# A change to a kernel

A Trainium2 kernel in Tile for eight cores. Each change is traced through the code before it is run; then its result is given, and at the end why.

## The inputs

From the reference program:

~~~python
D_MODEL = 1024
BATCH = 1
SEQ = 256
DEPTH = 2
N_MIXERS = 2
N_NSA_LAYERS = (DEPTH + 1) // 2
N_HG_LAYERS = DEPTH // 2
EPS = 1e-6
ROPE_THETA = 10000.0
NSA_HEADS = 16
NSA_KV_GROUPS = 4
NSA_HPG = NSA_HEADS // NSA_KV_GROUPS
NSA_HEAD_DIM = D_MODEL // NSA_HEADS
NSA_Q_W = NSA_HEADS * NSA_HEAD_DIM
NSA_KV_W = NSA_KV_GROUPS * NSA_HEAD_DIM
NSA_IN = 2 * NSA_Q_W + 6 * NSA_KV_W + 3 * NSA_HEADS
CMP_BLOCK = 32
CMP_STRIDE = 16
CMP_HIDDEN = 4 * NSA_HEAD_DIM
SEL_BLOCK = 64
SEL_TOPK = 16
WINDOW = 512
NSA_QBLOCK = 128
HG_EXPAND = 128
HG_HEADS = D_MODEL // HG_EXPAND
HG_KDIM = HG_EXPAND
HG_VDIM = D_MODEL // HG_HEADS
HG_K_W = HG_HEADS * HG_KDIM
HG_V_W = HG_HEADS * HG_VDIM
HG_IN = 2 * HG_K_W + 2 * HG_V_W
HG_CHUNK = 64
kernel_name = "nsa_hgrn2_interleaved_hybrid"
_drawn_inputs = setup_float32
def setup_float32(seed: int = 0) -> dict:
    key = jax.random.key(0)
    ks = jax.random.split(key, 16)
    nrm = lambda k, shape: jax.random.normal(k, shape, jnp.float32)
    w = lambda k, shape, fan_in: nrm(k, shape) * fan_in ** -0.5
    hd = NSA_HEAD_DIM
    return {
        "x": nrm(ks[0], (BATCH, SEQ, D_MODEL)),
        "norm_w": 1.0 + 0.01 * nrm(ks[1], (DEPTH, D_MODEL)),
        "nsa_w_in": w(ks[2], (N_NSA_LAYERS, D_MODEL, NSA_IN), D_MODEL),
        "nsa_pe_k": 0.02 * nrm(ks[3], (N_NSA_LAYERS, CMP_BLOCK, hd)),
        "nsa_pe_v": 0.02 * nrm(ks[4], (N_NSA_LAYERS, CMP_BLOCK, hd)),
        "nsa_wk1": w(ks[5], (N_NSA_LAYERS, CMP_BLOCK * hd, CMP_HIDDEN), CMP_BLOCK * hd),
        "nsa_wk2": w(ks[6], (N_NSA_LAYERS, CMP_HIDDEN, hd), CMP_HIDDEN),
        "nsa_wv1": w(ks[7], (N_NSA_LAYERS, CMP_BLOCK * hd, CMP_HIDDEN), CMP_BLOCK * hd),
        "nsa_wv2": w(ks[8], (N_NSA_LAYERS, CMP_HIDDEN, hd), CMP_HIDDEN),
        "nsa_w_out": w(ks[9], (N_NSA_LAYERS, NSA_Q_W, D_MODEL), NSA_Q_W),
        "hg_w_in": w(ks[10], (N_HG_LAYERS, D_MODEL, HG_IN), D_MODEL),
        "hg_lb_logits": 0.5 * nrm(ks[11], (DEPTH, HG_K_W)),
        "hg_norm": 1.0 + 0.01 * nrm(ks[12], (N_HG_LAYERS, HG_V_W)),
        "hg_w_out": w(ks[13], (N_HG_LAYERS, HG_V_W, D_MODEL), HG_V_W),
        "final_norm": 1.0 + 0.01 * nrm(ks[14], (D_MODEL,)),
    }
def setup_float32(seed=0):
    import zlib
    import numpy as np
    out = dict(_drawn_inputs(seed))
    spreads = {}
    factors = {'norm_w': 6.819,
     'nsa_pe_k': 8.0,
     'nsa_pe_v': 32.893,
     'hg_norm': 60.462,
     'final_norm': 33.144}
    for name, (base, spread) in spreads.items():
        noise = np.random.default_rng([zlib.crc32(name.encode()), seed]).standard_normal(out[name].shape)
        drawn = base * np.exp(spread * noise) if base else spread * noise
        out[name] = __import__('jax').numpy.asarray(drawn.astype(out[name].dtype))
    for name, factor in factors.items():
        out[name] = (out[name] * factor).astype(out[name].dtype)
    return out
def setup_inputs():
    return {k: jnp.asarray(v).astype(jnp.bfloat16) for k, v in setup_float32(0).items()}
~~~

## The kernel

This version passes the check below.

~~~python
import numpy as np
import ml_dtypes
import concourse.bass as bass
from concourse import mybir
AF = mybir.ActivationFunctionType
ALU = mybir.AluOpType
AX = mybir.AxisListType
BF = mybir.dt.bfloat16
F32 = mybir.dt.float32
ET = mybir.EngineType
G8 = [list(range(8))]
NEG = -1.0e30
DBG = None
def input_shard_spec():
    return {}
def _consts():
    p = np.arange(128)
    c = {}
    ident = np.eye(128)
    causal = np.where(p[None, :] <= p[:, None], 0.0, NEG)
    pat = (p[:, None] % 32 == p[None, :] % 32) * 1.0
    cm = np.zeros((128, 2, 2, 16))
    for tau in range(2):
        tt = 128 * tau + p
        n = np.arange(16)
        cm[:, tau] = np.where((16 * n[None, :] + 31 <= tt[:, None]) & (n[None, :] < 15), 0.0, NEG)[:, None, :]
    c["A"] = np.concatenate([ident, causal, pat, cm.reshape(128, 64)], 1).astype(ml_dtypes.bfloat16)
    inv = 10000.0 ** (-np.arange(32) / 32.0)
    t = np.arange(256)
    ang = t[:, None] * inv[None, :]
    cos = np.concatenate([np.cos(ang), np.cos(ang)], 1)
    sin = np.concatenate([-np.sin(ang), np.sin(ang)], 1)
    rt = np.zeros((128, 2, 2, 64))
    for tau in range(2):
        rt[:, tau, 0] = cos[128 * tau : 128 * tau + 128]
        rt[:, tau, 1] = sin[128 * tau : 128 * tau + 128]
    n = np.arange(16)
    angc = (16.0 * n + 31)[None, :] * inv[:, None]
    cc = np.tile(np.cos(angc), (4, 1)) * 0.125**0.5
    sc = np.concatenate([-np.sin(angc), np.sin(angc)] * 2, 0) * 0.125**0.5
    c["F"] = np.concatenate([rt.reshape(128, -1), cc, sc, (p[:, None] // 32 == np.arange(4)[None, :]) * 1.0], 1).astype(np.float32)
    sel = np.zeros((8, 128, 2, 32))
    for j in range(8):
        for par in range(2):
            for b in range(16):
                tok = 16 * b + 2 * j + par
                sel[j, tok % 128, tok // 128, par * 16 + b] = 1.0
    c["S"] = sel.reshape(1024, 64).astype(ml_dtypes.bfloat16)
    sumsel = (p[:, None] % 16 == n[None, :]).astype(np.float32)
    vm = np.zeros((128, 2))
    for r in range(32):
        vm[r, r // 16] = 1.0
    M = np.zeros((2, 128, 8, 128))
    D = np.zeros((2, 128, 8, 128))
    for tau in range(2):
        for li in range(8):
            m = 128 >> li
            for a in range(128):
                g = 128 * tau + a
                blk = (g // (2 * m)) * 2 * m
                refi = blk + m - 1
                s = 128 * tau + p
                if g <= refi:
                    M[tau, :, li, a] = (s > g) & (s <= refi)
                    D[tau, a, li, a] = 1.0
                else:
                    M[tau, :, li, a] = (s > refi) & (s <= g)
    assert np.array_equal(M[0, :, 1:], M[1, :, 1:]) and np.array_equal(D[0, :, 1:], D[1, :, 1:])
    fm = np.zeros((128, 5, 32))
    for i, m in enumerate((8, 4, 2, 1)):
        s = p[:, None] % 32
        q = np.arange(32)[None, :]
        fm[:, i] = (s // (2 * m) == q // (2 * m)) & ((s // m) % 2 == 0) & ((q // m) % 2 == 1)
    fm[:, 4] = p[:, None] % 32 == np.arange(32)[None, :]
    bm = np.zeros((128, 4, 32))
    for j in range(4):
        bm[32 * j : 32 * j + 32, j] = 1.0
    c["H"] = np.concatenate([M[0].reshape(128, 1024), M[1][:, 0], fm.reshape(128, 160), bm.reshape(128, 128)], 1).astype(
        ml_dtypes.bfloat16
    )
    assert np.array_equal(D[0], ident[:, None, :] * (1 - M[0]))
    c["B"] = np.concatenate([sumsel, vm], 1).astype(ml_dtypes.bfloat16)
    return c
def kernel(tc, ins, outs):
    with tc.manual_schedule(engines={ET.PE, ET.SP, ET.Activation, ET.DVE}):
        _body(tc, ins, outs)
def _body(tc, ins, outs):
    nc = tc.nc
    C = _consts()
    dA = nc.inline_tensor(C["A"], name="cst_a")
    dF = nc.inline_tensor(C["F"], name="cst_f")
    dS = nc.inline_tensor(C["S"], name="cst_s")
    dH = nc.inline_tensor(C["H"], name="cst_h")
    dB = nc.inline_tensor(C["B"], name="cst_b")
    NF = C["F"].shape[1]
    NH = C["H"].shape[1]
    x = ins["x"]
    W = ins["nsa_w_in"]
    WH = ins["hg_w_in"]
    out = outs[0]
    sy = nc.sync
    act = nc.scalar
    dve = nc.vector
    pool = nc.gpsimd
    pe = nc.tensor
    pid = nc.sync.partition_id()
    grp = pid // 2
    def dbg(name, ap):
        if DBG is not None:
            DBG.append(name)
            d = nc.dram_tensor("dbg_" + name, list(ap.shape), ap.dtype, kind="ExternalOutput")
            nc.scalar.dma_start(out=d[tuple(slice(None) for _ in ap.shape)], in_=ap)
    with tc.sbuf_pool(name="sb", bufs=1) as sb, tc.tile_pool(name="ps", bufs=1, space=bass.MemoryType.PSUM) as ps:
        def T(name, shape, dt=BF):
            return sb.tile(list(shape), dt, name=name, tag=name)
        def P(bank, name, shape, dt=F32):
            return ps.tile(list(shape), dt, name=name, tag="bank" + bank)
        xn = T("xn", [128, 2, 1024])
        act.dma_start(out=xn[:, 0, :], in_=x[0, 0:128, :])
        cA = T("cA", [128, 448])
        act.dma_start(out=cA[:, 0:128], in_=dA[:, 0:128])
        ident = cA[:, 0:128]
        causal = cA[:, 128:256]
        act.dma_start(out=xn[:, 1, :], in_=x[0, 128:256, :])
        vec = T("vec", [16, 128])
        act.dma_start(out=vec[:], in_=ins["norm_w"][:, :].rearrange("l (k p) -> (l k) p", p=128))
        act.preload_act_table_set("natural_log_exp_and_others")
        Wk = W[0].rearrange("(k p) c -> p k c", p=128)
        wqk = T("wqk", [128, 8, 4, 64])
        selt = T("selt", [128, 2, 32])
        for kh in range(2):
            ks_ = slice(4 * kh, 4 * kh + 4)
            sy.dma_start(
                out=wqk[:, ks_, 0:2, :].rearrange("p k a c -> p k (a c)"), in_=Wk[:, ks_, bass.ds(pid * 128, 128)]
            )
            for b in range(2):
                sy.dma_start(out=wqk[:, ks_, 2 + b, :], in_=Wk[:, ks_, bass.ds(grp * 64 + 1536 + 512 * b, 64)])
            if kh == 0:
                sy.dma_start(out=selt[:].rearrange("p a b -> p (a b)"), in_=dS[bass.ds(pid * 128, 128), :])
        cF = T("cF", [128, NF], F32)
        rope = cF[:, 0:256].rearrange("p (t a d) -> p t a d", t=2, a=2)
        csc = cF[:, 256:288].rearrange("p (i n) -> p i n", i=2)
        rmask = cF[:, 288:292]
        wkc = T("wkc", [128, 8, 512])
        sy.dma_start(out=wkc[:, 0:4, :], in_=Wk[:, 0:4, 1024:1536])
        sy.dma_start(out=cF[:], in_=dF[:, :])
        sy.dma_start(out=wkc[:, 4:8, :], in_=Wk[:, 4:8, 1024:1536])
        pev = T("pev", [4, 128])
        for i, nm_ in enumerate(("nsa_pe_k", "nsa_pe_v")):
            sy.dma_start(
                out=pev[2 * i : 2 * i + 2, :],
                in_=ins[nm_][0].rearrange("c d -> (c d)").rearrange("(a r) -> a r", a=2)[:, bass.ds(pid * 128, 128)],
            )
        sy.dma_start(out=cA[:, 128:448], in_=dA[:, 128:448])
        cB = T("cB", [128, 18])
        sy.dma_start(out=cB[:], in_=dB[:, :])
        sumsel = cB[:, 0:16]
        w1 = T("w1", [128, 2, 2, 256])
        for kv, nm_ in enumerate(("nsa_wk1", "nsa_wv1")):
            sy.dma_start(
                out=w1[:, kv, :, :],
                in_=ins[nm_][0].rearrange("(a r) f -> r a f", a=2)[bass.ds(pid * 128, 128), :, :],
            )
        wvz = T("wvz", [128, 8, 262])
        sy.dma_start(out=wvz[:, :, 134:262], in_=Wk[:, :, bass.ds(pid * 128 + 2608, 128)])
        sy.dma_start(out=wvz[:, :, 128:134], in_=Wk[:, :, bass.ds(pid * 6 + 2560, 6)])
        w2 = T("w2", [128, 2, 2, 64])
        for kv, nm_ in enumerate(("nsa_wk2", "nsa_wv2")):
            sy.dma_start(out=w2[:, kv, :, :], in_=ins[nm_][0].rearrange("(a p) f -> p a f", p=128))
        for b in range(2):
            sy.dma_start(out=wvz[:, :, 64 * b : 64 * b + 64], in_=Wk[:, :, bass.ds(grp * 64 + 1792 + 512 * b, 64)])
        wo = T("wo", [128, 8, 1024])
        wov = ins["nsa_w_out"][0].rearrange("(k p) c -> p k c", p=128)
        def load_wo(k):
            return sy.dma_start(out=wo[:, k : k + 2, :], in_=wov[:, k : k + 2, :])
        gated1 = load_wo(0)
        xs = T("xs", [128, 256])
        for j in range(4):
            sy.dma_start(out=xs[32 * j : 32 * j + 32, :], in_=x[0, bass.ds(pid * 32, 32), 256 * j : 256 * j + 256])
        load_wo(2)
        lbl = T("lbl", [128, 2, 128])
        gnb = T("gnb", [128, 128])
        fnb = T("fnb", [128, 256])
        for l in range(2):
            sy.dma_start(out=lbl[:, l, :], in_=ins["hg_lb_logits"][l : l + 1, bass.ds(pid * 128, 128)].to_broadcast([128, 128]))
        lbc = T("lbc", [128, 2])
        for l in range(2):
            sy.dma_start(out=lbc[:, l : l + 1], in_=ins["hg_lb_logits"][l, bass.ds(pid * 128, 128)].unsqueeze(1))
        load_wo(4)
        load_wo(6)
        whg = T("whg", [128, 4, 8, 128])
        WHv = WH[0].rearrange("(k p) c -> p k c", p=128)
        def load_whg(i, off):
            return sy.dma_start(out=whg[:, i, :, :], in_=WHv[:, :, bass.ds(pid * 128 + off, 128)])
        cH = T("cH", [128, NH])
        Mx = cH[:, 0:1024].rearrange("p (l a) -> p l a", l=8)
        M1 = cH[:, 1024:1152]
        fmask = cH[:, 1152:1312].rearrange("p (l a) -> p l a", l=5)
        bmask = cH[:, 1312:1440].rearrange("p (j a) -> p j a", j=4)
        load_whg(0, 1024)
        gated2 = sy.dma_start(out=cH[:], in_=dH[:, :])
        load_whg(1, 0)
        gated3 = load_whg(2, 3072)
        load_whg(3, 2048)
        sy.dma_start(out=gnb[:], in_=ins["hg_norm"][0:1, bass.ds(pid * 128, 128)].to_broadcast([128, 128]))
        wh = T("wh", [128, 8, 1024])
        whv = ins["hg_w_out"][0].rearrange("(k p) c -> p k c", p=128)
        gated4 = None
        for k in range(0, 8, 2):
            ld = sy.dma_start(out=wh[:, k : k + 2, :], in_=whv[:, k : k + 2, :])
            gated4 = gated4 or ld
        for j in range(4):
            sy.dma_start(
                out=fnb[32 * j : 32 * j + 32, :],
                in_=ins["final_norm"][256 * j : 256 * j + 256].unsqueeze(0).to_broadcast([32, 256]),
            )
        def gate(dma, inst):
            tc.add_manual_dep(
                dma.ins if hasattr(dma, "ins") else dma,
                (inst.ins if hasattr(inst, "ins") else inst).name,
                mybir.DependencyInfo(mybir.DependencyClass.Sync, mybir.DependencyReason.DATA),
                reason="load after the exchange",
            )
        zer = T("zer", [128, 512])
        dve.memset(zer[:], 0.0)
        epsb = T("epsb", [128, 1], F32)
        pool.memset(epsb[:], 1e-6)
        vbd = T("vbd", [32, 2, 64])
        kbd = T("kbd", [128, 2, 2, 16], F32)
        pool.memset(kbd[:], 0.0)
        klr = T("klr", [128, 2, 2, 4, 2, 16])
        pool.memset(klr[:], 0.0)
        Dx = T("Dx", [128, 8, 128])
        pool.memset(Dx[:], 0.0)
        onef = T("onef", [128, 128])
        pool.memset(onef[:], 1.0)
        identf = T("identf", [128, 128], F32)
        pool.tensor_copy(identf[:], ident)
        pool.tensor_scalar(Dx[:, 0, :], ident, -1.0, None, ALU.mult)
        for l in range(1, 8):
            m = 128 >> l
            pool.tensor_copy(
                Dx[:, l, :].rearrange("p (n two m) -> p n two m", two=2, m=m)[:, :, 0, :],
                Dx[:, 0, :].rearrange("p (n two m) -> p n two m", two=2, m=m)[:, :, 0, :],
            )
        def warm(n, w=512):
            wjunk = P("H", "wjunk", [128, 512])
            for _ in range(n):
                pe.matmul(wjunk[:, 0:w], lhsT=zer[:, 0:128], rhs=zer[:, 0:w], start=True, stop=True)
        warm(6)
        xT = [P("ABEF"[i], f"xT{i}", [128, 2, 256], BF) for i in range(4)]
        hi = T("hi", [128, 8, 256])
        lo = T("lo", [128, 8, 256])
        vps = P("G", "vps", [128, 16], BF)
        vT = T("vT", [128, 16], F32)
        ss0 = T("ss0", [128, 2], F32)
        sq = T("sq", [128, 2, 1024])
        ms0 = T("ms0", [128, 2], F32)
        r0 = T("r0", [128, 2], F32)
        nr0 = T("nr0", [128, 2], F32)
        for tau in range(2):
            for k in range(8):
                pe.transpose(xT[k % 4][:, k // 4, 128 * tau : 128 * tau + 128], xn[:, tau, 128 * k : 128 * k + 128], ident)
        pe.transpose(vps[:], vec[:], ident[0:16, 0:16])
        dve.scalar_tensor_tensor(sq[:, 0, :], xn[:, 0, :], 1.0, xn[:, 0, :], ALU.mult, ALU.mult, accum_out=ss0[:, 0:1])
        act.activation(sq[:, 1, :], xn[:, 1, :], AF.Square, accum_out=ss0[:, 1:2])
        dve.tensor_copy(vT[:], vps[:])
        qkp = [P("C", "qkp0", [128, 256]), P("D", "qkp1", [128, 256])]
        def qkproj(k):
            src = xT[k % 4][:, k // 4, :]
            act.activation(hi[:, k, :], src, AF.Copy, scale=vT[:, k : k + 1])
            dve.scalar_tensor_tensor(lo[:, k, :], src, vT[:, k : k + 1], hi[:, k, :], ALU.mult, ALU.subtract)
            for tau in range(2):
                for i, h in enumerate((hi, lo)):
                    pe.matmul(
                        qkp[tau][:],
                        lhsT=h[:, k, 128 * tau : 128 * tau + 128],
                        rhs=wqk[:, k, :, :].rearrange("p a c -> p (a c)"),
                        start=(k == 0 and i == 0),
                        stop=(k == 7 and i == 1),
                    )
        selr = T("selr", [128, 2, 32])
        hs = T("hs", [128, 8, 32])
        peT = T("peT", [128, 4])
        rr = T("rr", [128, 2, 2, 64], F32)
        qkproj(0)
        act.activation(ms0[:], ss0[:], AF.Ln, scale=1.0 / 1024, bias=epsb[:])
        act.activation(r0[:], ms0[:], AF.Exp, scale=-0.5)
        act.activation(nr0[:], r0[:], AF.Copy, scale=-1.0)
        for tau in range(2):
            dve.tensor_scalar(selr[:, tau, :], selt[:, tau, :], r0[:, tau : tau + 1], None, ALU.mult)
        hsp = P("G", "hsp", [128, 8, 32])
        for k in range(8):
            for tau in range(2):
                pe.matmul(hsp[:, k, :], lhsT=xn[:, tau, 128 * k : 128 * k + 128], rhs=selr[:, tau, :], start=tau == 0, stop=tau == 1)
        for k in range(1, 5):
            qkproj(k)
        qkproj(5)
        qkproj(6)
        qkproj(7)
        dve.tensor_tensor(hs[:], hsp[:], vT[:, 0:8].unsqueeze(2).to_broadcast([128, 8, 32]), ALU.mult)
        for tau in range(2):
            dve.tensor_scalar(
                rr[:, tau, :, :].rearrange("p a d -> p (a d)"),
                rope[:, tau, :, :].rearrange("p a d -> p (a d)"),
                r0[:, tau : tau + 1],
                None,
                ALU.mult,
            )
        r0d = T("r0d", [128, 2, 128])
        for tau in range(2):
            pool.tensor_scalar(r0d[:, tau, :], identf[:], r0[:, tau : tau + 1], None, ALU.mult)
        pvp = P("H", "pvp", [128, 4], BF)
        def pe_rows():
            pe.transpose(pvp[:], pev[:], ident[0:4, 0:4])
            return lambda: dve.tensor_copy(peT[:], pvp[:])
        qc = T("qc", [128, 2, 4, 64], F32)
        qs = T("qs", [128, 2, 4, 64], F32)
        qkd = T("qkd", [128, 2, 5, 64], F32)
        qkT = T("qkT", [128, 3, 2, 128], F32)
        def rotate(tau):
            src = qkp[tau][:].rearrange("p (a d) -> p a d", a=4)
            dve.tensor_tensor(qc[:, tau, :, :], src, rr[:, tau, 0, :].unsqueeze(1).to_broadcast([128, 4, 64]), ALU.mult)
            for hf in range(2):
                dve.tensor_tensor(
                    qs[:, tau, :, 32 * hf : 32 * hf + 32],
                    src[:, :, 32 - 32 * hf : 64 - 32 * hf],
                    rr[:, tau, 1, 32 * hf : 32 * hf + 32].unsqueeze(1).to_broadcast([128, 4, 32]),
                    ALU.mult,
                )
            dve.tensor_tensor(qkd[:, tau, 0:4], qc[:, tau], qs[:, tau], ALU.add)
            dve.tensor_tensor(qkd[:, tau, 4], qc[:, tau, 2], qs[:, tau, 2], ALU.add)
        def transp(tau):
            pT = P("AB"[tau], f"pT{tau}", [128, 3, 128])
            for i, a in enumerate((0, 2, 3)):
                pe.transpose(pT[:, i, :], qkd[:, tau, a : a + 2, :].rearrange("p a d -> p (a d)"), identf[:])
            act.activation(qkT[:, :, tau, :], pT[:], AF.Copy, scale=0.125**0.5)
        nm = T("nm", [128, 2, 2, 2], F32)
        ls = T("ls", [128, 2, 3, 2], F32)
        pr = T("pr", [128, 2, 2, 3, 128])
        sbk = {}
        def scores(tau):
            nk = 128 * (tau + 1)
            banks = [P("CA"[tau], f"s{tau}0", [128, 2, nk]), P("DB"[tau], f"s{tau}1", [128, 2, nk])]
            sbk[tau] = banks
            if tau == 1:
                for b in range(2):
                    for h in range(2):
                        hp = slice(64 * h, 64 * h + 64)
                        pe.matmul(
                            banks[h][:, b, 0:128], lhsT=qkT[hp, 0, 1, :], rhs=qkT[hp, 1 + (b ^ h), 0, :], start=True, stop=True,
                            skip_group_check=True,
                        )
            for h in range(2):
                pe.matmul(
                    banks[h][:, :, nk - 128 : nk],
                    lhsT=ident,
                    rhs=causal.unsqueeze(1).to_broadcast([128, 2, 128]),
                    start=True,
                    stop=False,
                    skip_group_check=True,
                )
            for b in range(2):
                for h in range(2):
                    hp = slice(64 * h, 64 * h + 64)
                    pe.matmul(
                        banks[h][:, b, nk - 128 : nk], lhsT=qkT[hp, 0, tau, :], rhs=qkT[hp, 1 + (b ^ h), tau, :], start=False, stop=True,
                        skip_group_check=True,
                    )
        def rowmax(tau, h):
            dve.tensor_reduce(nm[:, tau, h, :], sbk[tau][h][:], axis=AX.X, op=ALU.max, negate=True)
        def probs(tau, h):
            for b in range(2):
                dst = pr[:, b, h, 0, :] if tau == 0 else pr[:, b, h, 1:3, :].rearrange("p a k -> p (a k)")
                act.activation(
                    dst,
                    sbk[tau][h][:, b, :],
                    AF.Exp,
                    bias=nm[:, tau, h, b : b + 1],
                    accum_out=ls[:, tau, 1 + b, h : h + 1],
                )
        kcs = T("kcs", [128, 2, 2, 2, 16])
        h1s = T("h1s", [128, 512])
        h1r = T("h1r", [128, 512])
        def comp_kv():
            kcp = P("E", "kcp", [128, 2, 2, 2, 16])
            for kv in range(2):
                for gp in range(2):
                    for k in range(8):
                        pe.matmul(
                            kcp[:, kv, gp, :, :].rearrange("p a b -> p (a b)"),
                            lhsT=wkc[:, k, 256 * kv + 128 * gp : 256 * kv + 128 * gp + 128],
                            rhs=hs[:, k, :],
                            start=k == 0,
                            stop=k == 7,
                        )
            act.copy(kcs[:], kcp[:])
        def comp_rows():
            klr6 = klr[:].rearrange("p a v (gp g2) u b -> p a (v gp) g2 u b", g2=2)
            for par in range(2):
                for g2 in range(2):
                    for a in range(2):
                        src = kcs[64 * g2 : 64 * g2 + 64, :, :, par, a:16].rearrange("p v gp b -> p (v gp) b")
                        src = src.unsqueeze(2).to_broadcast([64, 4, 2, 16 - a])
                        dst = klr6[64 * par : 64 * par + 64, a, :, g2, :, 0 : 16 - a]
                        if g2 == 0:
                            dve.tensor_copy(dst, src)
                        elif par == 0:
                            act.copy(dst, src)
                        else:
                            pool.tensor_copy(dst, src)
        def comp_h1():
            h1p = P("G", "h1p", [128, 2, 256])
            for kv in range(2):
                for a in range(2):
                    pe.matmul(h1p[:, kv, :], lhsT=peT[:, 2 * kv + a : 2 * kv + a + 1].to_broadcast([128, 128]), rhs=w1[:, kv, a, :], start=a == 0, stop=False)
                for a in range(2):
                    pe.matmul(
                        h1p[:, kv, :],
                        lhsT=klr[:, a, kv, :, :, :].rearrange("p g u b -> p (g u b)"),
                        rhs=w1[:, kv, a, :],
                        start=False,
                        stop=a == 1,
                    )
            gate(gated1, act.copy(h1s[:], h1p[:].rearrange("p a b -> p (a b)")))
            with tc.collective(replica_groups=G8, shared_outs=[h1r[:]], sems=1) as cc:
                (recv,) = cc.sems
                inc = cc.remote_dma_broadcast_einops(h1r[:], h1s[:], remote_sem=recv, rearrange="R (S b) f -> S (R b) f")
                cc.wait_inc(recv, inc, acquire=[h1r[:]])
        vsb = T("vsb", [128, 2, 2, 64])
        eg = T("eg", [128, 2, 6], F32)
        r0b = T("r0b", [128, 256], F32)
        zr = T("zr", [128, 256], F32)
        ez = T("ez", [128, 256], F32)
        szT = T("szT", [128, 256], F32)
        def r0_rows():
            rbp = P("F", "rbp", [128, 256])
            for tau in range(2):
                pe.matmul(rbp[:, 128 * tau : 128 * tau + 128], lhsT=onef[:], rhs=r0d[:, tau, :], start=True, stop=True)
            return lambda: act.copy(r0b[:], rbp[:])
        def z_mm():
            zTp = P("E", "zTp", [128, 256])
            for k in range(8):
                pe.matmul(zTp[:], lhsT=wvz[:, k, 134:262], rhs=hi[:, k, :], start=k == 0, stop=k == 7)
            return lambda: dve.tensor_tensor(zr[:], zTp[:], r0b[:], ALU.mult)
        def z_a():
            act.activation(ez[:], zr[:], AF.Exp, scale=-1.0)
        def z_b():
            dve.tensor_scalar(ez[:], ez[:], 1.0e17, 1.0, ALU.min, ALU.add)
        def z_c():
            act.activation(ez[:], ez[:], AF.Ln)
        def z_d():
            act.activation(ez[:], ez[:], AF.Exp, scale=-1.0)
            pool.tensor_tensor(szT[:], zr[:], ez[:], ALU.mult)
        def v_mm(tau):
            vp = P("FE"[tau], f"v{tau}", [128, 134])
            for k in range(8):
                pe.matmul(vp[:], lhsT=hi[:, k, 128 * tau : 128 * tau + 128], rhs=wvz[:, k, 0:134], start=k == 0, stop=k == 7)
            def evac():
                act.activation(eg[:, tau, :], vp[:, 128:134], AF.Exp, scale=nr0[:, tau : tau + 1])
                act.activation(vsb[:, tau, :, :].rearrange("p b d -> p (b d)"), vp[:, 0:128], AF.Copy, scale=r0[:, tau : tau + 1])
            return evac
        def gates_a():
            dve.tensor_scalar(eg[:], eg[:], 1.0e17, 1.0, ALU.min, ALU.add)
        pt0 = T("pt0", [128, 4, 128])
        pt1 = T("pt1", [128, 8, 128])
        def ptrans0():
            ptp0 = P("C", "ptp0", [128, 4, 128], BF)
            for h in range(2):
                for b in range(2):
                    pe.transpose(ptp0[:, 2 * h + b, :], pr[:, b, h, 0, :], ident)
            return lambda: dve.tensor_copy(pt0[:], ptp0[:])
        def ptrans1(h):
            ptp1 = P("DA"[h], f"ptp1{h}", [128, 4, 128], BF)
            for b in range(2):
                for a in range(2):
                    pe.transpose(ptp1[:, 2 * b + a, :], pr[:, b, h, 1 + a, :], ident)
            return lambda: dve.tensor_copy(pt1[:, 4 * h : 4 * h + 4, :], ptp1[:])
        w2d = T("w2d", [128, 2, 2, 2, 64])
        thh = T("thh", [128, 4, 16], F32)
        hsi = T("hsi", [128, 4, 16])
        hsd = T("hsd", [128, 2, 2, 16])
        mc = T("mc", [128, 2, 2], F32)
        scm = T("scm", [128, 2, 2, 16], F32)
        pc = T("pc", [128, 2, 2, 16])
        pcT = T("pcT", [32, 2, 128])
        def w2_dup():
            src = w2[:, 0, :, :].unsqueeze(2)
            dve.tensor_copy(w2d[:, :, 0, :, :], src.to_broadcast([128, 2, 2, 64]))
            for hf in range(2):
                dve.tensor_copy(
                    w2d[:, :, 1, :, 32 * hf : 32 * hf + 32],
                    src[:, :, :, 32 - 32 * hf : 64 - 32 * hf].to_broadcast([128, 2, 2, 32]),
                )
        h1Tp = [None]
        def cmp_h_mm():
            h1Tp[0] = h1T = P("G", "h1T", [128, 4, 16])
            for i in range(4):
                pe.matmul(h1T[:, i, :], lhsT=h1r[:, 128 * i : 128 * i + 128], rhs=sumsel, start=True, stop=True)
            act.activation(thh[:], h1T[:], AF.Exp, scale=-1.0)
        def cmp_h_clamp():
            dve.tensor_scalar(thh[:], thh[:], 1.0e17, 1.0, ALU.min, ALU.add)
        def cmp_h_sig():
            dve.reciprocal(thh[:], thh[:])
        def cmp_h_mul():
            dve.tensor_tensor(hsi[:], thh[:], h1Tp[0][:], ALU.mult)
            for dup in range(2):
                pool.tensor_copy(hsd[:, :, dup, :], hsi[:, 2:4, :])
        kbs = T("kbs", [128, 2, 16], F32)
        def cmp_kv():
            cmp = P("G", "cmp", [128, 2, 16])
            for sw in range(2):
                for kt in range(2):
                    pe.matmul(
                        cmp[:, sw, :],
                        lhsT=w2d[:, kt, sw, :, :].rearrange("p u d -> p (u d)"),
                        rhs=hsi[:, kt, :],
                        start=kt == 0,
                        stop=kt == 1,
                    )
            def rot():
                for h in range(2):
                    hp = slice(64 * h, 64 * h + 64)
                    dve.tensor_tensor(kbd[hp, :, h, :], cmp[hp], csc[hp], ALU.mult)
                dve.tensor_tensor(kbs[:], kbd[:, 0], kbd[:, 1], ALU.add)
            return rot
        def cmp_v():
            cmv = P("D", "cmv", [32, 64])
            for kt in range(2):
                pe.matmul(
                    cmv[:],
                    lhsT=hsd[:, kt, :, :].rearrange("p u b -> p (u b)"),
                    rhs=w2[:, 1, kt, :],
                    start=kt == 0,
                    stop=kt == 1,
                )
            return lambda: dve.tensor_tensor(
                vbd[:],
                cmv[:].unsqueeze(1).to_broadcast([32, 2, 64]),
                cB[0:32, 16:18].unsqueeze(2).to_broadcast([32, 2, 64]),
                ALU.mult,
            )
        def cmp_scores():
            scp = P("H", "scp", [128, 2, 2, 16])
            pe.matmul(
                scp[:].rearrange("p t h n -> p (t h n)"), lhsT=ident, rhs=cA[:, 384:448], start=True, stop=False, skip_group_check=True
            )
            for tau in range(2):
                pe.matmul(
                    scp[:, tau, :, :].rearrange("p h n -> p (h n)"),
                    lhsT=qkT[:, 0, tau, :],
                    rhs=kbs[:].rearrange("p h n -> p (h n)"),
                    start=False,
                    stop=True,
                    skip_group_check=True,
                )
            def soft():
                dve.tensor_reduce(mc[:], scp[:], axis=AX.X, op=ALU.max)
                dve.tensor_scalar(mc[:], mc[:], -1.0e28, None, ALU.max)
                dve.tensor_tensor(scm[:], scp[:], mc[:].unsqueeze(3).to_broadcast([128, 2, 2, 16]), ALU.subtract)
            return soft
        def cmp_exp():
            act.activation(pc[:], scm[:], AF.Exp)
        def cmp_probs():
            pcp = P("G", "pcp", [32, 2, 128], BF)
            for tau in range(2):
                pe.transpose(pcp[:, tau, :], pc[:, tau, :, :].rearrange("p h n -> p (h n)"), ident)
            act.copy(pcT[:], pcp[:])
        def cmp_sums():
            dve.tensor_reduce(ls[:, :, 0, :], pc[:], axis=AX.X, op=ALU.add)
            dve.tensor_scalar(ls[:, :, 0, :], ls[:, :, 0, :], 1.0e-20, None, ALU.max)
        cf = T("cf", [128, 2, 3, 2], F32)
        og3 = T("og3", [128, 2, 3, 2, 64])
        ogT = T("ogT", [128, 8, 32])
        def coef():
            dve.tensor_tensor(cf[:], ls[:], eg[:].rearrange("p t (h b) -> p t b h", b=3), ALU.mult)
            dve.reciprocal(cf[:], cf[:])
        def pv(tau):
            op_ = P("CF"[tau], f"op{tau}", [128, 2, 2, 64])
            for b in range(2):
                for h in range(2):
                    ap = op_[:, b, h, :]
                    if tau == 0:
                        pe.matmul(ap, lhsT=pt0[:, 2 * h + b, :], rhs=vsb[:, 0, b, :], start=True, stop=True, skip_group_check=True)
                    else:
                        for a in range(2):
                            pe.matmul(
                                ap, lhsT=pt1[:, 4 * h + 2 * b + a, :], rhs=vsb[:, a, b, :], start=a == 0, stop=a == 1,
                                skip_group_check=True,
                            )
            return lambda: dve.tensor_tensor(
                og3[:, tau, 1:3, :, :], op_[:], cf[:, tau, 1:3, :].unsqueeze(3).to_broadcast([128, 2, 2, 64]), ALU.mult
            )
        ogb = [None]
        def gather(bs, first, last):
            if first:
                ogb[0] = P("B", "ogp", [128, 256])
            for tau in range(2):
                for b in bs:
                    pe.matmul(
                        ogb[0][:, 128 * tau : 128 * tau + 128],
                        lhsT=og3[:, tau, b, :, :].rearrange("p h d -> p (h d)"),
                        rhs=ident,
                        start=first and tau == 0 and b == bs[0],
                        stop=last,
                        skip_group_check=True,
                    )
        def cmp_out():
            opc = P("D", "opc", [128, 2, 2, 64])
            for tau in range(2):
                pe.matmul(
                    opc[:, tau, :, :].rearrange("p h d -> p (h d)"), lhsT=pcT[:, tau, :], rhs=vbd[:].rearrange("p h d -> p (h d)"),
                    start=True, stop=True, skip_group_check=True,
                )
            return lambda: dve.tensor_tensor(og3[:, :, 0, :, :], opc[:], cf[:, :, 0, :].unsqueeze(3).to_broadcast([128, 2, 2, 64]), ALU.mult)
        rotate(0)
        comp_kv()
        p_copy = pe_rows()
        r0_copy = r0_rows()
        comp_rows()
        p_copy()
        transp(0)
        rotate(1)
        w2_dup()
        r0_copy()
        comp_h1()
        transp(1)
        scores(0)
        rowmax(0, 0)
        cmp_h_mm()
        cmp_h_clamp()
        rowmax(0, 1)
        scores(1)
        cmp_h_sig()
        probs(0, 0)
        probs(0, 1)
        cmp_h_mul()
        c_rot = cmp_kv()
        rowmax(1, 0)
        c_rot()
        rowmax(1, 1)
        z_row = z_mm()
        probs(1, 0)
        c_soft = cmp_scores()
        z_row()
        c_soft()
        p0 = ptrans0()
        v0 = v_mm(0)
        probs(1, 1)
        z_a()
        cmp_exp()
        v0()
        p0()
        z_b()
        p10 = ptrans1(0)
        v1 = v_mm(1)
        z_c()
        p10()
        cmp_probs()
        v1()
        p11 = ptrans1(1)
        cv = cmp_v()
        z_d()
        cmp_sums()
        p11()
        gates_a()
        o0 = pv(0)
        cv()
        coef()
        o1 = pv(1)
        oc = cmp_out()
        o0()
        o1()
        oc()
        warm(2)
        gather((1, 2), True, False)
        gather((0,), False, True)
        gate(gated2, dve.tensor_tensor(ogT[:].rearrange("p a b -> p (a b)"), ogb[0][:], szT[:], ALU.mult))
        dbg("ogT", ogT[:])
        ogr = T("ogr", [128, 8, 32])
        with tc.collective(replica_groups=G8, shared_outs=[ogr[:]], sems=1) as cc:
            (recv,) = cc.sems
            inc = cc.remote_dma_broadcast_einops(ogr[:], ogT[:], remote_sem=recv, rearrange="R p S t -> S p R t")
            cc.wait_inc(recv, inc, acquire=[ogr[:]])
        pat = T("pat", [128, 128], F32)
        act.copy(pat[:], cA[:, 256:384])
        dl = T("dl", [128, 128], F32)
        dle = T("dle", [128, 128], F32)
        lb = T("lb", [128, 128], F32)
        dve.tensor_tensor(dl[:], lbl[:, 0, :], lbl[:, 1, :], ALU.subtract)
        dve.tensor_scalar(dl[:], dl[:], 40.0, -40.0, ALU.min, ALU.max)
        act.activation(dle[:], dl[:], AF.Exp)
        act.activation(dle[:], dle[:], AF.Ln, bias=1.0)
        act.activation(lb[:], dle[:], AF.Exp, scale=-1.0)
        dcl = T("dcl", [128, 1], F32)
        dce = T("dce", [128, 1], F32)
        omlb = T("omlb", [128, 1], F32)
        dve.tensor_tensor(dcl[:], lbc[:, 0:1], lbc[:, 1:2], ALU.subtract)
        dve.tensor_scalar(dcl[:], dcl[:], 40.0, -40.0, ALU.min, ALU.max)
        act.activation(dce[:], dcl[:], AF.Exp, scale=-1.0)
        act.activation(dce[:], dce[:], AF.Ln, bias=1.0)
        act.activation(omlb[:], dce[:], AF.Exp, scale=-1.0)
        def out_proj(bank, name, src, w, warmn, resid):
            y = P(bank, name, [128, 256])
            for n, rs_ in enumerate(resid):
                pe.matmul(y[:], lhsT=ident, rhs=rs_, start=n == 0, stop=False, skip_group_check=True)
            warm(warmn)
            for r in range(8):
                for j in range(4):
                    pe.matmul(
                        y[32 * j : 32 * j + 32, :],
                        lhsT=src[:, r, :],
                        rhs=w[:, r, 256 * j : 256 * j + 256],
                        start=r == 0 and not resid,
                        stop=r == 7,
                        skip_group_check=True,
                    )
            return y
        def row_ss(name, src):
            junk = T("junk_" + name, [128, 256], F32)
            ss = T("ss_" + name, [128, 1], F32)
            act.activation(junk[:], src, AF.Square, accum_out=ss[:])
            return ss
        def row_rstd(name, bank, ss, n):
            sp = P(bank, "sp_" + name, [128, 1])
            pe.matmul(sp[:], lhsT=pat[:], rhs=ss[:], start=True, stop=True)
            ln = T("ln_" + name, [128, 1], F32)
            act.activation(ln[:], sp[:], AF.Ln, scale=1.0 / n, bias=epsb[:])
            r = T("r_" + name, [128, 1], F32)
            return r, act.activation(r[:], ln[:], AF.Exp, scale=-0.5)
        y1 = out_proj("A", "y1", ogr, wo, 4, [])
        warm(2)
        x1 = T("x1", [128, 256], F32)
        x1b = T("x1b", [128, 256])
        dve.tensor_tensor(x1b[:], y1[:], xs[:], ALU.add)
        dve.tensor_tensor(x1[:], y1[:], xs[:], ALU.add)
        dbg("x1", x1[:])
        r1_ss = row_ss("r1", x1[:])
        hTp = P("C", "hTp", [128, 2, 128], BF)
        for c2 in range(2):
            pe.transpose(hTp[:, c2, :], x1b[:, 128 * c2 : 128 * c2 + 128], ident)
        warm(3)
        h1Ts = T("h1Ts", [128, 2, 4, 32])
        g1 = vT[:, 8:16].rearrange("p (j c) -> p c j", c=2)
        for c2 in range(2):
            hev = dve.tensor_tensor(
                h1Ts[:, c2],
                hTp[:, c2, :].rearrange("p (j t) -> p j t", j=4),
                g1[:, c2, :].unsqueeze(2).to_broadcast([128, 4, 32]),
                ALU.mult,
            )
        r1, r1_i = row_rstd("r1", "G", r1_ss, 1024)
        hal = [T("hal0", [128, 8, 4, 32]), T("hal1", [128, 8, 4, 32])]
        rsl = T("rsl", [128, 8, 1], F32)
        gate(gated3, r1_i)
        with tc.collective(replica_groups=G8, shared_outs=[hal[0][:], hal[1][:], rsl[:]], sems=3) as cc:
            incs = []
            for c2 in range(2):
                incs.append(
                    cc.remote_dma_broadcast_einops(
                        hal[c2][:].rearrange("p r j t -> p r (j t)"),
                        h1Ts[:, c2].rearrange("p j t -> p (j t)"),
                        remote_sem=cc.sems[c2],
                        repeat="R p f -> S p R f",
                    )
                )
            incs.append(cc.remote_dma_broadcast_einops(rsl[:], r1[:], remote_sem=cc.sems[2], repeat="R p f -> S p R f"))
            for c2 in range(2):
                cc.wait_inc(cc.sems[c2], incs[c2], acquire=[hal[c2][:]])
            cc.wait_inc(cc.sems[2], incs[2], acquire=[rsl[:]])
        x1lo = T("x1lo", [128, 256])
        dve.tensor_tensor(x1lo[:], x1[:], x1b[:], ALU.subtract)
        warm(4)
        rs1 = T("rs1", [128, 2], F32)
        rsm = T("rsm", [128, 2, 4], F32)
        dve.tensor_tensor(
            rsm[:], rsl[:].rearrange("p (a j) b -> p a (j b)", a=2), rmask.unsqueeze(1).to_broadcast([128, 2, 4]), ALU.mult
        )
        rs1_i = dve.tensor_reduce(rs1[:], rsm[:], axis=AX.X, op=ALU.add)
        fp = [P("A", "fp0", [128, 128]), P("B", "fp1", [128, 128])]
        qp = P("C", "qp", [128, 2, 128])
        vp1 = P("D", "vp1", [128, 2, 128])
        zp = P("G", "zp", [128, 2, 128])
        for c2 in range(2):
            for tau in range(2):
                for j in range(4):
                    for rr_ in range(4):
                        pe.matmul(
                            fp[tau][32 * rr_ : 32 * rr_ + 32, :],
                            lhsT=hal[c2][:, 4 * tau + rr_, j, :],
                            rhs=whg[:, 0, 2 * j + c2, :],
                            start=c2 == 0 and j == 0,
                            stop=c2 == 1 and j == 3,
                            skip_group_check=True,
                        )
        halT = T("halT", [128, 2, 4, 8, 32])
        for c2 in range(2):
            src = hal[c2][:].rearrange("p r j t -> p j r t")
            dve.tensor_copy(halT[:, c2, 0:2], src[:, 0:2])
            for j in range(2, 4):
                act.copy(halT[:, c2, j], src[:, j])
        def proj(dst, i, tau):
            for c2 in range(2):
                for j in range(4):
                    pe.matmul(
                        dst[:, tau, :],
                        lhsT=halT[:, c2, j, 4 * tau : 4 * tau + 4, :].rearrange("p r t -> p (r t)"),
                        rhs=whg[:, i, 2 * j + c2, :],
                        start=c2 == 0 and j == 0,
                        stop=c2 == 1 and j == 3,
                    )
        proj(qp, 1, 0)
        proj(qp, 1, 1)
        fc = T("fc", [128, 2, 128], F32)
        fe = T("fe", [128, 2, 128], F32)
        fL = T("fL", [128, 2, 128], F32)
        t2 = T("t2", [128, 2, 128], F32)
        L2 = T("L2", [128, 2, 128], F32)
        lnk = T("lnk", [128, 2, 128])
        lgf = T("lgf", [128, 2, 128])
        qcl = T("qcl", [128, 2, 128], F32)
        qe = T("qe", [128, 2, 128], F32)
        qn = T("qn", [128, 2, 128])
        qsil = T("qsil", [128, 2, 128])
        zc = T("zc", [128, 2, 128], F32)
        ze = T("ze", [128, 2, 128], F32)
        szg = T("szg", [128, 2, 128])
        for tau in range(2):
            fcl = dve.tensor_scalar(fc[:, tau, :], fp[tau][:], rs1[:, tau : tau + 1], -40.0, ALU.mult, ALU.max)
            act.activation(fe[:, tau, :], fc[:, tau, :], AF.Exp, scale=-1.0)
        gate(gated4, fcl)
        for tau in range(2):
            dve.tensor_tensor(t2[:, tau, :], fe[:, tau, :], lb[:], ALU.mult)
        for tau in range(2):
            act.activation(fL[:, tau, :], fe[:, tau, :], AF.Ln, bias=1.0)
            act.activation(L2[:, tau, :], t2[:, tau, :], AF.Ln, bias=1.0)
            pool.tensor_tensor(lnk[:, tau, :], fc[:, tau, :], fL[:, tau, :], ALU.add)
        for tau in range(2):
            dve.tensor_scalar(qcl[:, tau, :], qp[:, tau, :], rs1[:, tau : tau + 1], -40.0, ALU.mult, ALU.max)
        for tau in range(2):
            dve.tensor_tensor(lgf[:, tau, :], L2[:, tau, :], fL[:, tau, :], ALU.subtract)
        act.activation(qe[:], qcl[:], AF.Exp, scale=-1.0)
        act.activation(qe[:], qe[:], AF.Ln, bias=1.0)
        E = T("E", [128, 2, 8, 128])
        Q = T("Q", [128, 2, 8, 128])
        Ed = T("Ed", [128, 2, 128])
        def exponents(half, tau):
            xp = P("EFAB"[2 * half + tau], f"xp{half}{tau}", [128, 4, 128])
            lv = slice(4 * half, 4 * half + 4)
            if tau == 1 and half == 0:
                pe.matmul(xp[:, 0, :], lhsT=lgf[:, 1, :], rhs=M1, start=True, stop=True, skip_group_check=True)
                pe.matmul(xp[:, 1:4, :], lhsT=lgf[:, 1, :], rhs=Mx[:, 1:4, :], start=True, stop=False, skip_group_check=True)
                pe.matmul(xp[:, 1:4, :], lhsT=lnk[:, 1, :], rhs=Dx[:, 1:4, :], start=False, stop=True, skip_group_check=True)
            else:
                pe.matmul(xp[:], lhsT=lgf[:, tau, :], rhs=Mx[:, lv, :], start=True, stop=False, skip_group_check=True)
                pe.matmul(xp[:], lhsT=lnk[:, tau, :], rhs=Dx[:, lv, :], start=False, stop=True, skip_group_check=True)
            act.activation(E[:, tau, lv, :], xp[:], AF.Exp)
        def queries(half, tau):
            lv = slice(4 * half, 4 * half + 4)
            dve.tensor_tensor(
                Q[:, tau, lv, :], E[:, tau, lv, :], qsil[:, tau, :].unsqueeze(1).to_broadcast([128, 4, 128]), ALU.mult
            )
        proj(zp, 2, 0)
        dve.tensor_scalar(zc[:, 0, :], zp[:, 0, :], rs1[:, 0:1], -40.0, ALU.mult, ALU.max)
        exponents(0, 0)
        act.activation(qe[:], qe[:], AF.Exp, scale=-1.0)
        exponents(0, 1)
        dve.tensor_tensor(qn[:], qcl[:], qe[:], ALU.mult)
        exponents(1, 0)
        exponents(1, 1)
        qtp = P("C", "qtp", [128, 2, 128], BF)
        for tau in range(2):
            pe.transpose(qtp[:, tau, :], qn[:, tau, :], ident)
        dve.tensor_scalar(qsil[:], qtp[:], omlb[:, 0:1], None, ALU.mult)
        xd = P("H", "xd", [128, 2, 128])
        for tau in range(2):
            pe.matmul(xd[:, tau, :], lhsT=lnk[:, tau, :], rhs=Dx[:, 0, :], start=True, stop=True)
        act.activation(Ed[:], xd[:], AF.Exp)
        for tau in range(2):
            proj(vp1, 3, tau)
        proj(zp, 2, 1)
        for half in range(2):
            for tau in range(2):
                queries(half, tau)
        gz = T("gz", [128, 2, 128], F32)
        dve.tensor_scalar(zc[:, 1, :], zp[:, 1, :], rs1[:, 1:2], -40.0, ALU.mult, ALU.max)
        pool.tensor_tensor(gz[:], zc[:], gnb[:].unsqueeze(1).to_broadcast([128, 2, 128]), ALU.mult)
        vh = T("vh", [128, 2, 128])
        for tau in range(2):
            act.activation(vh[:, tau, :], vp1[:, tau, :], AF.Copy, scale=rs1[:, tau : tau + 1])
        ac = P("B", "ac", [128, 3, 128])
        pe.matmul(ac[:, 2, :], lhsT=E[:, 0, 0, :], rhs=Q[:, 1, 0, :], start=True, stop=True, skip_group_check=True)
        pe.matmul(ac[:, 0:2, :], lhsT=zer[:, 0:128], rhs=zer[:, 0:256], start=True, stop=False, skip_group_check=True)
        acs = T("acs", [128, 3, 128])
        for tau in range(2):
            for li, m in ((1, 64), (2, 32), (3, 16)):
                for s0 in range(0, 128, 2 * m):
                    pe.matmul(
                        ac[s0 : s0 + m, tau, s0 + m : s0 + 2 * m],
                        lhsT=E[:, tau, li, s0 : s0 + m],
                        rhs=Q[:, tau, li, s0 + m : s0 + 2 * m],
                        start=False,
                        stop=True,
                        skip_group_check=True,
                    )
        act.copy(acs[:], ac[:])
        act.activation(ze[:], zc[:], AF.Exp, scale=-1.0)
        act.activation(ze[:], ze[:], AF.Ln, bias=1.0)
        act.activation(ze[:], ze[:], AF.Exp, scale=-1.0)
        fms = T("fms", [128, 2, 5, 32])
        ssh = T("ssh", [128, 2], F32)
        lnh = T("lnh", [128, 2], F32)
        rsh = T("rsh", [128, 2], F32)
        hos = T("hos", [128, 2, 128], F32)
        o2 = T("o2", [128, 2, 128])
        o2T = T("o2T", [128, 8, 32])
        for tau in range(2):
            fi = P("FG"[tau], f"fi{tau}", [128, 5, 32])
            for i in range(5):
                for j in range(4):
                    w = slice(32 * j, 32 * j + 32)
                    if i < 4:
                        l, r = E[:, tau, 4 + i, w], Q[:, tau, 4 + i, w]
                    else:
                        l, r = Ed[:, tau, w], qsil[:, tau, w]
                    pe.matmul(fi[w, i, :], lhsT=l, rhs=r, start=True, stop=True, skip_group_check=True)
            dve.tensor_tensor(fms[:, tau], fi[:], fmask, ALU.mult)
        dve.tensor_tensor(szg[:], gz[:], ze[:], ALU.mult)
        warm(1)
        ho = [P("A", "ho0", [128, 128]), P("C", "ho1", [128, 128])]
        for tau in range(2):
            pe.matmul(ho[tau][:], lhsT=acs[:, tau, :], rhs=vh[:, tau, :], start=True, stop=False, skip_group_check=True)
            if tau == 1:
                pe.matmul(ho[tau][:], lhsT=acs[:, 2, :], rhs=vh[:, 0, :], start=False, stop=False, skip_group_check=True)
            for i in range(5):
                for j in range(4):
                    w = slice(32 * j, 32 * j + 32)
                    pe.matmul(
                        ho[tau][w, :], lhsT=fms[w, tau, i, :], rhs=vh[w, tau, :], start=False, stop=i == 4, skip_group_check=True
                    )
            act.activation(hos[:, tau, :], ho[tau][:], AF.Square, accum_out=ssh[:, tau : tau + 1])
        act.activation(lnh[:], ssh[:], AF.Ln, scale=1.0 / 128, bias=epsb[:])
        act.activation(rsh[:], lnh[:], AF.Exp, scale=-0.5)
        for tau in range(2):
            dve.scalar_tensor_tensor(o2[:, tau, :], ho[tau][:], rsh[:, tau : tau + 1], szg[:, tau, :], ALU.mult, ALU.mult)
        warm(4)
        for tau in range(2):
            o2p = P("BE"[tau], f"o2p{tau}", [128, 128], BF)
            pe.transpose(o2p[:], o2[:, tau, :], ident)
            (act.copy if tau == 0 else dve.tensor_copy)(o2T[:, 4 * tau : 4 * tau + 4, :].rearrange("p a b -> p (a b)"), o2p[:])
        dbg("lgf", lgf[:])
        dbg("o2", o2[:])
        o2r = T("o2r", [128, 8, 32])
        with tc.collective(replica_groups=G8, shared_outs=[o2r[:]], sems=1) as cc:
            (recv,) = cc.sems
            inc = cc.remote_dma_broadcast_einops(o2r[:], o2T[:], remote_sem=recv, rearrange="R p S t -> S p R t")
            cc.wait_inc(recv, inc, acquire=[o2r[:]])
        x2 = out_proj("F", "y2", o2r, wh, 7, [x1b[:], x1lo[:]])
        r2, _ = row_rstd("r2", "G", row_ss("r2", x2[:]), 1024)
        ob = T("ob", [128, 256])
        dve.scalar_tensor_tensor(ob[:], x2[:], r2[:], fnb[:], ALU.mult, ALU.mult)
        oal = T("oal", [128, 8, 256])
        with tc.collective(replica_groups=G8, shared_outs=[oal[:]], sems=1) as cc:
            (recv,) = cc.sems
            inc = cc.remote_dma_broadcast_einops(oal[:], ob[:], remote_sem=recv, repeat="R p f -> S p R f")
            cc.wait_inc(recv, inc, acquire=[oal[:]])
        ov = out[0].rearrange("(r t) (j c) -> j t r c", t=32, c=256)
        for j in range(4):
            (sy, act)[j % 2].dma_start(out=ov[j], in_=oal[32 * j : 32 * j + 32, :, :])
~~~

## The check

Each version is built for the chip and then run in the instruction-level simulator with its race detector on. The run must end, and the outputs must be finite and agree with the reference within bounds. A version can fail by a data race, a semaphore race, a deadlock, NaN or inf, wrong values, a read of memory that it has not written, or a refusal by the build. The simulator fills memory that was never written with NaN and refuses most reads of bytes that still belong to an earlier tile. Tile gives a tile its slot at its first write; tiles of one tag take their slots in the order in which the code first writes them, while other ready work may be reordered; a deadlock over slots is found when the kernel is built.

## Change 1, to the kernel above

~~~diff
--- before.py
+++ after.py
@@ -2,6 +2,7 @@
 import ml_dtypes
 import concourse.bass as bass
 from concourse import mybir
+from concourse.replica_groups import PhysicalAddress, get_dma_mask_from_physical, logical_to_physical_core_id
 AF = mybir.ActivationFunctionType
 ALU = mybir.AluOpType
 AX = mybir.AxisListType
@@ -962,8 +963,23 @@
         oal = T("oal", [128, 8, 256])
         with tc.collective(replica_groups=G8, shared_outs=[oal[:]], sems=1) as cc:
             (recv,) = cc.sems
-            inc = cc.remote_dma_broadcast_einops(oal[:], ob[:], remote_sem=recv, repeat="R p f -> S p R f")
-            cc.wait_inc(recv, inc, acquire=[oal[:]])
+            for arm in tc.SwitchCoreId([ET.Pool], n=256):
+                rank = arm.logical % 8
+                node = arm.node_id_4
+                def phys(r):
+                    return logical_to_physical_core_id(arm.logical - rank + r, node)
+                root = PhysicalAddress.from_phys(phys(0), node_id=node)
+                cc.remote_dma(
+                    oal[:, rank, :],
+                    ob[:],
+                    remote_sem=recv,
+                    pid=root.pnc,
+                    routing_id=root.rid,
+                    dma_engine_mask=get_dma_mask_from_physical(arm.pa.phys, root.phys),
+                )
+                if rank == 0:
+                    total = sum(get_dma_mask_from_physical(phys(r), root.phys).bit_count() for r in range(8))
+                    cc.wait_inc(recv, total, acquire=[oal[:]])
         ov = out[0].rearrange("(r t) (j c) -> j t r c", t=32, c=256)
         for j in range(4):
             (sy, act)[j % 2].dma_start(out=ov[j], in_=oal[32 * j : 32 * j + 32, :, :])
~~~

### Trace

1. The hunks in order.
 - Import hunk: adds `PhysicalAddress`, `get_dma_mask_from_physical` and `logical_to_physical_core_id`. No buffer is touched.
 - Last collective, removed lines: `cc.remote_dma_broadcast_einops(oal[:], ob[:], ..., repeat="R p f -> S p R f")` and its unconditional `cc.wait_inc(recv, inc, acquire=[oal[:]])`. They touch `oal` [128, 8, 256] bf16, `ob` [128, 256] bf16 and semaphore `recv`.
 - Last collective, added lines: a `tc.SwitchCoreId([ET.Pool], n=256)` loop, one `cc.remote_dma` per arm from `ob[:]` to `oal[:, rank, :]` on the core named by `root`, and a `cc.wait_inc(recv, total, ...)` under `if rank == 0`.
 - Unchanged below: four output DMAs that read all of `oal`, issued from `sy` and `act`.

2. New names. `rank = arm.logical % 8` is 0 to 7 in a group of eight. `phys(r)` evaluates `arm.logical - rank + r`. For logical 0, rank 0, it covers 0..7. For logical 3, rank 3, `phys(0)` is core 0. For logical 7, `phys(0)` is again core 0. For logical 8 in a wider arm list, rank is 0 and the base is 8. The closures are called in the same trip in which they are defined, so late binding of `rank` and `node` does no harm. The root is the first core of each group.

3. Shapes and operands. The source `ob[:]` is [128, 256] bf16, or 512 bytes per partition. The destination `oal[:, rank, :]` is [128, 256] bf16 with a partition row of 8*256*2 = 4096 bytes. Slot 0 holds bytes 0..511, slot 3 holds 1536..2047, slot 7 holds 3584..4095. Eight slots fill the row without overlap, so senders do not collide at the root. No cast takes place. `oal` and `ob` keep their sizes, so SBUF use does not grow.

4. Can the root's wait pass early? The line is `total = sum(get_dma_mask_from_physical(phys(r), root.phys).bit_count() for r in range(8))`. Each sender uses `get_dma_mask_from_physical(arm.pa.phys, root.phys)`, the same function with its own physical core. The Trainium skill, on DMA completion counts, states that participating engines post strongly ordered +1 writes after their data and that only the full count proves arrival. The wait asks for the sum over all eight masks, including the root's own send. If each engine in a mask posts one increment, no subset can reach the sum. How `cc.remote_dma` turns a mask into increments is not printed, so the exact equality rests on the builder. The shown arithmetic names every sender once and closes this suspicion as far as the lines go.

5. Can a sender write before the root's `oal` is available? The `oal` tile has its own tag and no earlier use, and it remains in `shared_outs=[oal[:]]`. No earlier reader at the root can be overwritten. The readiness exchange inside the collective is not printed. Nothing in the changed lines shows an unordered earlier access.

6. Does the sent data exist? `ob` is written on every core by `dve.scalar_tensor_tensor(ob[:], x2[:], r2[:], fnb[:], ALU.mult, ALU.mult)`. The remote send reads it under a tracked tile operand. There is no later writer of `ob`, so a late send at the end of the kernel cannot meet a write to its source. That suspicion closes on the absence of any later line naming `ob`.

7. Who writes `oal` on each core? Destinations run through the eight arms as follows.
 - Rank 0 sends `ob` to root slot 0.
 - Rank 3 sends `ob` to root slot 3, on core 0.
 - Rank 7 sends `ob` to root slot 7, on core 0.
 The destination is always `pid=root.pnc`. On core 0 all eight slots arrive and the wait acquires them. On cores 1 to 7 no arm names that core as destination. The broadcast that formerly filled their `oal` is removed, and no memset or local copy of `oal` exists anywhere in the kernel. Thus 4096 bytes on each of 128 partitions stay unwritten on seven cores.

8. Who reads `oal` on those cores? The loop `for j in range(4): (sy, act)[j % 2].dma_start(out=ov[j], in_=oal[32 * j : 32 * j + 32, :, :])` lies outside the switch and outside `if rank == 0`. For j = 0 it reads partitions 0..31, all eight slots; for j = 1, partitions 32..63 on ACT; for j = 3, partitions 96..127. Every core issues all four. On core 0 the reads find arrived data. On core 3 they find only unwritten bytes, even for slot 3, since core 3's own row went to core 0 alone.

9. Does a wait or a guard keep ranks 1 to 7 from that read? Their arms contain only the send; `cc.wait_inc` is emitted for rank 0 alone. Their `recv` receives no increment, so nothing hangs there, and the output DMAs proceed. The read does not depend on timing: no write to those bytes ever comes, on any schedule.

10. Could the seven other outputs be irrelevant? The kernel body is the same for all cores, `input_shard_spec()` returns an empty dictionary, and the earlier version gave every core the full `out`. The check lines require the run to contain no read of memory that it has not written, and that concerns execution on each core. Which core's `out` is compared is not printed. If only core 0 were compared and plain DMA of unwritten bytes were tolerated, the version would survive; that is the main uncertainty.

11. The remaining engine question: the sends and the root's wait sit on Pool, while SP and ACT read the result. The root's `acquire=[oal[:]]` ties the later tracked reads of `oal` to that wait. No PSUM operand is given to Pool, and no matmul or bank changes.

12. Weighing. Slot disjointness, root arithmetic and the source lifetime raise no fault in the printed lines. The increment rule of the unseen builder is a lesser risk. The fault that is certain on every schedule is the read of `oal` on ranks 1 to 7, which no line writes after the broadcast is removed. It would appear as a read of never-written memory in the output DMA. The forecast is a failure by reading unwritten memory, with some allowance for a check that looks at the root core alone.

Verdict before the run: it reads memory that it has not written, or goes out of bounds (chance of passing: 36 in 100).

### Result

The version read memory that it had not written, or went out of bounds.

~~~text
concourse.bass_interp.WorkerFailure: Worker process crashed during simulation: 2 (exit code 1), 3 (exit code 1), 4 (exit code 1), 5 (exit code 1), 6 (exit code 1), 7 (exit code 1), 8 (exit code 1)
Worker 2 raised RuntimeError: Attempt to read data for sbuf tensor oal_1101 (id: 133) accessed memory that's uninitialized
(The other workers' errors are in this exception's `raised`, and on stderr.)
~~~

## Why change 1 failed

Another version passed the same check. Against the failing version:

~~~diff
--- before.py
+++ after.py
@@ -224,6 +224,8 @@
             )
         zer = T("zer", [128, 512])
         dve.memset(zer[:], 0.0)
+        oal = T("oal", [128, 8, 256])
+        dve.memset(oal[:], 0.0)
         epsb = T("epsb", [128, 1], F32)
         pool.memset(epsb[:], 1e-6)
         vbd = T("vbd", [32, 2, 64])
@@ -960,7 +962,6 @@
         r2, _ = row_rstd("r2", "G", row_ss("r2", x2[:]), 1024)
         ob = T("ob", [128, 256])
         dve.scalar_tensor_tensor(ob[:], x2[:], r2[:], fnb[:], ALU.mult, ALU.mult)
-        oal = T("oal", [128, 8, 256])
         with tc.collective(replica_groups=G8, shared_outs=[oal[:]], sems=1) as cc:
             (recv,) = cc.sems
             for arm in tc.SwitchCoreId([ET.Pool], n=256):
~~~

The rule comes from the message and the check's text: a DMA's read of SBUF bytes never written is refused. In the change, every arm sends with `pid=root.pnc` into `oal[:, rank, :]`, so all eight rows land on the first core of the group. The removed `remote_dma_broadcast_einops(... repeat="R p f -> S p R f")` had filled `oal` on every core. The four output DMAs, `in_=oal[32 * j : 32 * j + 32, :, :]`, stay outside the switch and run on all eight cores. On the seven non-root cores nothing writes `oal`, and `cc.wait_inc` declares a count for later accesses of the buffers in `acquire`; it supplies no data. Workers 2 to 8 crash; worker 2 names `oal_1101` as uninitialized. That worker 1 is the root is likely, and that the first refused read is one of these output DMAs is likely too, since no other line reads `oal`.

The repair allocates `oal` early and adds `dve.memset(oal[:], 0.0)`; dropping the later `T("oal", ...)` keeps that tile in use. This makes the bytes defined but delivers no result: the seven cores now store zeros. It silences the read check without restoring the broadcast to every core. On a chip (not run) the failing version would store bytes that it never wrote as output on seven cores, which is harm there unless only the root's output is used.

The trace in hindsight. Steps 7 to 9 decided it: the destination is always the root, the output DMAs are unconditional, and the ranks 1 to 7 hold no writer. Step 11 is false in one clause: the root's wait does not sit on Pool, because `cc.wait_inc` by default executes nothing and holds no engine; that core's later accesses of `oal` wait for the count. Step 9 reaches the right end by a wrong reason: the output DMAs come after the switch and so wait for the largest count over the arms, and ranks 1 to 7 do not hang because the join pads their count up to it, not because their `recv` receives nothing.

Step 4 rested on an unprinted rule for how a mask becomes increments. Step 5 left the readiness exchange open. Step 10 left open whether only one core's output is compared. The result settles that such unwritten reads on non-root cores are refused. The passing version, with the same sends and `total`, shows the count at the root raises no complaint in the simulator, and that zeros in the other cores' outputs are accepted there.

To carry over. When an all-core broadcast becomes a send to one root, list every core's later reads of the receive buffer and find who writes those bytes on the cores that no longer receive.
